# S5 input-projection matmuls: a half-swapped copy of u, so that real and imaginary parts use different row groups

A Trainium2 kernel in raw Bass, reviewed for correctness before it was run.

## The reference

~~~python
import math
import jax, jax.numpy as jnp
from jax import lax
import numpy as np
D_MODEL = 1024
BATCH = 1
SEQ = 256
DEPTH = 1
N_META = 16
S5_GROUP = 16
S5_GROUPS = 32
S5_WIDTH = S5_GROUP * S5_GROUPS
S5_STATE = 64
DT_MIN = 0.001
DT_MAX = 0.1
HG_HEADS = 4
HG_HEAD_DIM = 128
HG_WIDTH = HG_HEADS * HG_HEAD_DIM
CHUNK = 64
N_BRANCH = 2
IN_WIDTH = S5_WIDTH + 4 * HG_WIDTH + N_BRANCH * D_MODEL
IN_SPLITS = (S5_WIDTH, S5_WIDTH + HG_WIDTH, S5_WIDTH + 2 * HG_WIDTH,
             S5_WIDTH + 3 * HG_WIDTH, S5_WIDTH + 4 * HG_WIDTH)
N_EXPERTS = 32
TOP_K = 4
D_EXPERT = D_MODEL
SWIGLU_ALPHA = 1.702
SWIGLU_LIMIT = 7.0
MOE_BLOCK = 256
EPS = 1e-6
kernel_name = "hybrid_s5_hgrn2_moe_meta"
def rmsnorm(x, gain):
    x32 = x.astype(jnp.float32)
    y = x32 * lax.rsqrt(jnp.mean(x32 * x32, axis=-1, keepdims=True) + EPS)
    return (y * gain.astype(jnp.float32)).astype(x.dtype)
def s5_mixer(u, lam_re, lam_im, log_dt, b_re, b_im, c_re, c_im, d_skip, w_glu):
    f32 = jnp.float32
    bsz, seq_len, _ = u.shape
    u32 = u.astype(f32).reshape(bsz, seq_len, S5_GROUPS, S5_GROUP)
    lam = lax.complex(lam_re.astype(f32), lam_im.astype(f32))
    dt = jnp.exp(log_dt.astype(f32))[:, None]
    lam_bar = jnp.exp(lam * dt)
    b_mat = lax.complex(b_re.astype(f32), b_im.astype(f32))
    b_bar = ((lam_bar - 1.0) / lam)[:, :, None] * b_mat
    bu = jnp.einsum('gph,blgh->blgp', b_bar, u32.astype(jnp.complex64))
    a = jnp.broadcast_to(lam_bar, bu.shape)
    def combine(left, right):
        a_l, b_l = left
        a_r, b_r = right
        return a_r * a_l, a_r * b_l + b_r
    _, states = lax.associative_scan(combine, (a, bu), axis=1)
    c_mat = lax.complex(c_re.astype(f32), c_im.astype(f32))
    y = jnp.real(jnp.einsum('ghp,blgp->blgh', c_mat, states)) + d_skip.astype(f32) * u32
    y = jax.nn.gelu(y.reshape(bsz, seq_len, S5_WIDTH))
    return y * jax.nn.sigmoid(y @ w_glu.astype(f32))
def hgrn2_mixer(q, fpre, v, g, lb, gn_gain):
    f32 = jnp.float32
    bsz, seq_len, _ = q.shape
    f = lb + (1.0 - lb) * jax.nn.sigmoid(fpre.astype(f32))
    logf = jnp.log(f)
    k = 1.0 - f
    q = jax.nn.silu(q.astype(f32))
    v = v.astype(f32)
    pad = CHUNK - N_META
    def to_chunks(t):
        t = jnp.pad(t, ((0, 0), (pad, 0), (0, 0)))
        n_chunks = t.shape[1] // CHUNK
        t = t.reshape(bsz, n_chunks, CHUNK, HG_HEADS, HG_HEAD_DIM)
        return t.transpose(1, 0, 3, 2, 4)
    qc, kc, vc, lc = to_chunks(q), to_chunks(k), to_chunks(v), to_chunks(logf)
    bc = jnp.cumsum(lc, axis=3)
    causal = jnp.tril(jnp.ones((CHUNK, CHUNK), dtype=bool))[:, :, None]
    def step(state, inp):
        qi, ki, vi, bi = inp
        diff = bi[:, :, :, None, :] - bi[:, :, None, :, :]
        decay = jnp.exp(jnp.where(causal, diff, -jnp.inf))
        scores = jnp.einsum('bhid,bhjd,bhijd->bhij', qi, ki, decay)
        o = scores @ vi + jnp.einsum('bhid,bhde->bhie', qi * jnp.exp(bi), state)
        b_last = bi[:, :, -1:, :]
        state = (jnp.exp(b_last[:, :, 0, :, None]) * state
                 + jnp.einsum('bhjd,bhje->bhde', ki * jnp.exp(b_last - bi), vi))
        return state, o
    s0 = jnp.zeros((bsz, HG_HEADS, HG_HEAD_DIM, HG_HEAD_DIM), f32)
    _, o = lax.scan(step, s0, (qc, kc, vc, bc))
    o = o.transpose(1, 0, 3, 2, 4).reshape(bsz, -1, HG_HEADS, HG_HEAD_DIM)[:, pad:]
    o = o * lax.rsqrt(jnp.mean(o * o, axis=-1, keepdims=True) + EPS)
    o = o.reshape(bsz, seq_len, HG_WIDTH) * gn_gain.astype(f32)
    return o * jax.nn.silu(g.astype(f32))
def moe(xn, w_router, b_router, w_gate_up, b_gate_up, w_down, b_down):
    f32 = jnp.float32
    bsz, seq_len, d = xn.shape
    tokens = xn.reshape(-1, d)
    n_tok = tokens.shape[0]
    logits = (tokens @ w_router + b_router).astype(f32)
    top_logits, top_idx = lax.top_k(logits, TOP_K)
    top_w = jax.nn.softmax(top_logits, axis=-1)
    n_assign = n_tok * TOP_K
    flat_e = top_idx.reshape(-1).astype(jnp.int32)
    flat_tok = jnp.repeat(jnp.arange(n_tok, dtype=jnp.int32), TOP_K)
    flat_w = top_w.reshape(-1)
    order = jnp.argsort(flat_e)
    sorted_e = flat_e[order]
    counts = jnp.bincount(flat_e, length=N_EXPERTS).astype(jnp.int32)
    padded = (counts + MOE_BLOCK - 1) // MOE_BLOCK * MOE_BLOCK
    padded_end = jnp.cumsum(padded)
    padded_start = padded_end - padded
    start = jnp.cumsum(counts) - counts
    rank = jnp.arange(n_assign, dtype=jnp.int32) - start[sorted_e]
    dest = padded_start[sorted_e] + rank
    n_blocks = -(-n_assign // MOE_BLOCK) + N_EXPERTS
    n_rows = n_blocks * MOE_BLOCK
    row_tok = jnp.full((n_rows,), n_tok, dtype=jnp.int32).at[dest].set(flat_tok[order])
    row_w = jnp.zeros((n_rows,), f32).at[dest].set(flat_w[order])
    block_start = jnp.arange(n_blocks, dtype=jnp.int32) * MOE_BLOCK
    block_e = jnp.minimum(jnp.searchsorted(padded_end, block_start, side='right'), N_EXPERTS - 1)
    tokens_pad = jnp.concatenate([tokens, jnp.zeros((1, d), tokens.dtype)], axis=0)
    x_rows = tokens_pad[row_tok].reshape(n_blocks, MOE_BLOCK, d)
    def expert_block(args):
        xb, e = args
        gu = xb @ w_gate_up[e] + b_gate_up[e]
        gate = jnp.minimum(gu[:, ::2], SWIGLU_LIMIT)
        up = jnp.clip(gu[:, 1::2], -SWIGLU_LIMIT, SWIGLU_LIMIT)
        glu = gate * jax.nn.sigmoid(gate * SWIGLU_ALPHA)
        return ((up + 1.0) * glu) @ w_down[e] + b_down[e]
    y_rows = lax.map(expert_block, (x_rows, block_e)).reshape(n_rows, d)
    y = jax.ops.segment_sum(y_rows * row_w[:, None].astype(y_rows.dtype), row_tok,
                            num_segments=n_tok + 1)[:n_tok]
    return y.reshape(bsz, seq_len, d).astype(xn.dtype)
def setup_inputs(seed: int = 0) -> dict:
    key = jax.random.key(seed)
    ks = jax.random.split(key, 32)
    f32 = jnp.float32
    nrm = lambda k, shape, scale: jax.random.normal(k, shape, f32) * scale
    L_ = DEPTH
    x = jax.random.normal(ks[0], (BATCH, SEQ, D_MODEL), f32)
    meta_tokens = nrm(ks[1], (N_META, D_MODEL), 1.0)
    norm1_gain = 1.0 + nrm(ks[2], (L_, D_MODEL), 0.02)
    w_in = nrm(ks[3], (L_, D_MODEL, IN_WIDTH), D_MODEL ** -0.5)
    s5_lambda_re = -0.5 * jnp.exp(nrm(ks[4], (L_, S5_GROUPS, S5_STATE), 0.01))
    s5_lambda_im = (jnp.pi * jnp.arange(S5_STATE, dtype=f32))[None, None, :] + nrm(ks[5], (L_, S5_GROUPS, S5_STATE), 0.01)
    s5_log_dt = jax.random.uniform(ks[6], (L_, S5_GROUPS), f32, math.log(DT_MIN), math.log(DT_MAX))
    s5_b_re = nrm(ks[7], (L_, S5_GROUPS, S5_STATE, S5_GROUP), (2 * S5_GROUP) ** -0.5)
    s5_b_im = nrm(ks[8], (L_, S5_GROUPS, S5_STATE, S5_GROUP), (2 * S5_GROUP) ** -0.5)
    s5_c_re = nrm(ks[9], (L_, S5_GROUPS, S5_GROUP, S5_STATE), (2 * S5_STATE) ** -0.5)
    s5_c_im = nrm(ks[10], (L_, S5_GROUPS, S5_GROUP, S5_STATE), (2 * S5_STATE) ** -0.5)
    s5_d = nrm(ks[11], (L_, S5_GROUPS, S5_GROUP), 1.0)
    s5_w_glu = nrm(ks[12], (L_, S5_WIDTH, S5_WIDTH), S5_WIDTH ** -0.5)
    hgrn_lb_logits = nrm(ks[13], (L_ + 1, HG_WIDTH), 0.1)
    hgrn_norm_gain = 1.0 + nrm(ks[14], (L_, HG_WIDTH), 0.02)
    w_branch_s5 = nrm(ks[15], (L_, S5_WIDTH, D_MODEL), S5_WIDTH ** -0.5)
    w_branch_hgrn = nrm(ks[16], (L_, HG_WIDTH, D_MODEL), HG_WIDTH ** -0.5)
    w_out = nrm(ks[17], (L_, D_MODEL, D_MODEL), D_MODEL ** -0.5)
    norm2_gain = 1.0 + nrm(ks[18], (L_, D_MODEL), 0.02)
    w_router = nrm(ks[19], (L_, D_MODEL, N_EXPERTS), D_MODEL ** -0.5)
    b_router = nrm(ks[20], (L_, N_EXPERTS), 0.01)
    w_gate_up = nrm(ks[21], (L_, N_EXPERTS, D_MODEL, 2 * D_EXPERT), D_MODEL ** -0.5)
    b_gate_up = nrm(ks[22], (L_, N_EXPERTS, 2 * D_EXPERT), 0.01)
    w_down = nrm(ks[23], (L_, N_EXPERTS, D_EXPERT, D_MODEL), D_EXPERT ** -0.5)
    b_down = nrm(ks[24], (L_, N_EXPERTS, D_MODEL), 0.01)
    final_norm_gain = 1.0 + nrm(ks[25], (D_MODEL,), 0.02)
    return {"x": x, "meta_tokens": meta_tokens, "norm1_gain": norm1_gain, "w_in": w_in,
            "s5_lambda_re": s5_lambda_re, "s5_lambda_im": s5_lambda_im, "s5_log_dt": s5_log_dt,
            "s5_b_re": s5_b_re, "s5_b_im": s5_b_im, "s5_c_re": s5_c_re, "s5_c_im": s5_c_im,
            "s5_d": s5_d, "s5_w_glu": s5_w_glu, "hgrn_lb_logits": hgrn_lb_logits,
            "hgrn_norm_gain": hgrn_norm_gain, "w_branch_s5": w_branch_s5, "w_branch_hgrn": w_branch_hgrn,
            "w_out": w_out, "norm2_gain": norm2_gain, "w_router": w_router, "b_router": b_router,
            "w_gate_up": w_gate_up, "b_gate_up": b_gate_up, "w_down": w_down, "b_down": b_down,
            "final_norm_gain": final_norm_gain}
def reference(x, meta_tokens, norm1_gain, w_in, s5_lambda_re, s5_lambda_im, s5_log_dt,
              s5_b_re, s5_b_im, s5_c_re, s5_c_im, s5_d, s5_w_glu, hgrn_lb_logits,
              hgrn_norm_gain, w_branch_s5, w_branch_hgrn, w_out, norm2_gain, w_router, b_router,
              w_gate_up, b_gate_up, w_down, b_down, final_norm_gain):
    f32 = jnp.float32
    bsz = x.shape[0]
    meta = jnp.broadcast_to(meta_tokens[None].astype(x.dtype), (bsz, N_META, D_MODEL))
    h = jnp.concatenate([meta, x], axis=1)
    lower_bounds = jnp.cumsum(jax.nn.softmax(hgrn_lb_logits.astype(f32), axis=0), axis=0)
    for l in range(DEPTH):
        xn = rmsnorm(h, norm1_gain[l])
        proj = xn @ w_in[l]
        u, q, fpre, v, og, gates = jnp.split(proj, IN_SPLITS, axis=-1)
        y_s5 = s5_mixer(u, s5_lambda_re[l], s5_lambda_im[l], s5_log_dt[l], s5_b_re[l], s5_b_im[l],
                        s5_c_re[l], s5_c_im[l], s5_d[l], s5_w_glu[l])
        y_hg = hgrn2_mixer(q, fpre, v, og, lower_bounds[l], hgrn_norm_gain[l])
        gate_s5, gate_hg = jnp.split(jax.nn.sigmoid(gates.astype(f32)), N_BRANCH, axis=-1)
        merged = (gate_s5 * (y_s5 @ w_branch_s5[l].astype(f32))
                  + gate_hg * (y_hg @ w_branch_hgrn[l].astype(f32)))
        h = h + merged.astype(h.dtype) @ w_out[l]
        h = h + moe(rmsnorm(h, norm2_gain[l]), w_router[l], b_router[l], w_gate_up[l],
                    b_gate_up[l], w_down[l], b_down[l])
    y = rmsnorm(h, final_norm_gain)[:, N_META:]
    return y
_drawn_inputs = setup_inputs
def setup_inputs(seed=0):
    import zlib
    import numpy as np
    out = dict(_drawn_inputs(seed))
    spreads = {}
    factors = {'s5_lambda_re': 200.0,
     'hgrn_lb_logits': 3.065,
     'hgrn_norm_gain': 2.841,
     'b_gate_up': 8.0,
     'b_down': 8.0,
     'final_norm_gain': 21.922,
     's5_lambda_im': 27.776,
     's5_log_dt': 31.496,
     's5_b_re': 34.928,
     's5_b_im': 52.752,
     's5_c_re': 27.056,
     's5_c_im': 25.032}
    for name, (base, spread) in spreads.items():
        noise = np.random.default_rng([zlib.crc32(name.encode()), seed]).standard_normal(out[name].shape)
        drawn = base * np.exp(spread * noise) if base else spread * noise
        out[name] = __import__('jax').numpy.asarray(drawn.astype(out[name].dtype))
    for name, factor in factors.items():
        out[name] = (out[name] * factor).astype(out[name].dtype)
    return out
~~~

## The kernel before

This version passed the check below.

Parts that the change does not touch are left out, as marked.

~~~python
from contextlib import ExitStack
import numpy as np
import concourse.bass as bass
from concourse import mybir
F32 = mybir.dt.float32
I32 = mybir.dt.int32
U32 = mybir.dt.uint32
ALU = mybir.AluOpType
ACT = mybir.ActivationFunctionType
AX = mybir.AxisListType.X
P = 128
META, SEQ = 16, 256
TOK = META + SEQ
D = 1024
KD = D // P
W5 = 512
KW = W5 // P
HEADS = 4
STATES = 32 * 64
ST = STATES // P
TT = SEQ // P
E = 32
TOPK = 4
SLOTS = 64
EXTRA = 20
ITEMS = E + EXTRA
UP, DOWN = 4, 2
PIECES = UP + DOWN
PC = 4096
PLACES = 10
HEAD, ROUND = 2, 5
HOME = [4, 5, 2, 3, 8, 9, 6, 7, 0, 1]
RING = 8
EPS = 1e-6
LIMIT = 7.0
LEVELS = [64, 32, 16, 8, 4, 2, 1]
MAGIC = 1.5 * 2.0 ** 23
TWO_PI = 6.2831850
GELU_C = 2 * 0.7978845608028654
C_ID, C_TRI, C_MASK = 0, P, 2 * P
C_T = C_MASK + len(LEVELS) * 64
C_IE = C_T + TOK
C_IS = C_IE + E
C_GC = C_IS + SLOTS
C_GB = C_GC + 4
C_PI = C_GB + 2
C_SEL = C_PI + 1
C_ALL = C_SEL + META
# ... lines 49 to 68 left out
def build(nc, a, out):
    with ExitStack() as ctx:
        def sb(name, shape, dt=F32):
            return ctx.enter_context(nc.sbuf_tensor(name, shape, dt))
        def sem(name):
            return ctx.enter_context(nc.semaphore(name))
# ... lines 75 to 100 left out
        BEYOND = 6144
# ... lines 102 to 121 left out
        kT = at(ringf, 2 * PC + 1024, KW, TOK)
        bT = at(ringf, 2 * PC + 2112, KW, TOK)
        xmn = ringf[0:META, 2 * PC:2 * PC + D]
        xm = ringf[0:META, 2 * PC + 1024:2 * PC + 1024 + D]
        s5r = at(ringf[0:ST], 2 * PC + 2112, 8, P)
        s5q = at(ringf[0:ST], 2 * PC + 3136, 3, P)
        B0 = 3 * PC
        NT = TOK
        work = [at(ringf, B0 + i * NT, NT) for i in range(17)]
        turns, rnd, frac = work[0:2], work[2:4], work[4:6]
        sinT, cosT, rot = work[6:8], work[8:10], work[10:14]
        absf, zre, zim = work[14:17]
        H0 = B0 + 17 * NT
        xre = [at(ringf, H0 + i * SEQ, SEQ) for i in range(8)]
        xim = [at(ringf, H0 + (8 + i) * SEQ, SEQ) for i in range(8)]
        bre = at(ringf, H0, ST, 16)
        bim = at(ringf, H0 + 256, ST, 16)
        bb = [at(ringf, H0 + 512 + 256 * i, ST, 16) for i in range(4)]
        bz = at(ringf, H0 + 1536, 2, 4, P)
        cn = at(ringf, H0 + 2560, 2, 4, 64)
        cz = at(ringf, H0 + 3072, 2, 4, P)
        xs = at(ringf, H0 + 4096, D)
        xs2 = at(ringf, H0 + 5120, D)
        v_parts = xs[:, 0:W5]
        M0 = B0
        y5 = at(ringf, M0, KW, SEQ)
        yt = at(ringf, M0 + 1024, KW, SEQ)
        qe = at(ringf, M0 + 1024, 1024)
        dgs = at(ringf, M0 + 1024, 1024)
        g5 = at(ringf, M0 + 2048, KW, SEQ)
        bc = at(ringf, M0 + 3072, 1024)
        st0 = at(ringf, M0 + 3072, KW, P)
        st1 = at(ringf, M0 + 3584, KW, P)
        kh = at(ringf, M0 + 4096, KW, 144)
        qk = at(ringf, M0 + 5696, 1024)
        stot = at(ringf, M0 + 6720, 8, P)
        khT = at(ringf, M0 + 7744, KW, P)
        sg = at(ringf, M0 + 8720, KW, SEQ)
        osg = at(ringf, M0 + 9744, KW, SEQ)
        eb = at(ringf, M0 + 9744, 1024)
        kc = at(ringf, M0 + 10768, 1024)
        dec = [at(ringf, M0 + 4672, 1024), at(ringf, 2 * PC + 3072, 1024)]
        tmpl = at(rout, 512, 8, 64)
# ... lines 165 to 193 left out
        ps = [ctx.enter_context(nc.psum_tensor(f"ps{i}", [P, 512], F32)) for i in range(8)]
        lg, ex, mask = ([rout[:, 64 * j + 32 * t:64 * j + 32 * t + E] for t in range(TT)] for j in range(3))
        mx = [rout[:, 320 + 8 * t:328 + 8 * t] for t in range(TT)]
        nmx = [rout[:, 336 + t:337 + t] for t in range(TT)]
        den = [rout[:, 338 + t:339 + t] for t in range(TT)]
        ixf = [rout[:, 340 + 4 * t:344 + 4 * t] for t in range(TT)]
        cnt, cx, first = (rout[0:E, 348 + j:349 + j] for j in range(3))
        neg = rout[0:E, 352:352 + P]
        oh = rout[0:E, 480:480 + ITEMS + 2]
        oh_up = [rout[E * g:E * (g + 1), 480:480 + ITEMS + 2] for g in range(1, 4)]
        oh_all = rout[:, 480:480 + ITEMS + 2]
        ohc = rout[0:E, 534:534 + EXTRA]
        j3 = rout[0:E, 576:576 + 3 * EXTRA]
        half = rout[0:1, 636:638]
        slT = rout[0:E, 640:640 + SEQ]
        wtT = rout[0:E, 896:896 + SEQ]
        islot = at(rout, 1152, TT, ITEMS + 2)
        iwt = at(rout, 1264, TT, ITEMS + 2)
        slot, wt = ([table[:, t, 0:E] for t in range(TT)] for table in (islot, iwt))
        s = {}
        for n in """consts xload0 xload1 meta rows ident_in gain1_in gain1_turned gain1_ready s5rows bload cload glu_w branch5_w branchh_w out_w expert_rows
                    router_w router_b lastgain win0 win1 out_stored
                    ones_set xs_ready turned_x xnT_ready turned_m
                    rows_turned s5rows_turned s5cols_ready s5r_exp s5r_ang s5r_sin s5r_v
                    bz_ready b_turned b_laid c_turned c_laid
                    proj proj_free bu bu_free ph rounded sines xs5 ysum
                    gelu_in gelu_sig g5_ready glu_mm glu_sig q_sig og_sig logf
                    kq_ready kc_ready og_gated c_ready decay_in decay_out level_in level_mm level_used diag_mm
                    eb_out kh_in kh_exp kh_ready kh_turned khT_ready st_mm st1_ready stot_ready
                    qe_ready o_mm o2_ready ms_mm yh_ready y5_ready gate_sig br_mm mrg_ready wo_mm
                    x2_ready logit_mm logits_in exped mask_ready
                    rank_mm slot_ready tr_mm cnt_ready start_mm oh_ready item_mm idx_ready
                    rms_out pcol_in inv_m xm_ready ohb_used mixed sum_turned sumT_ready wrt_ready inv_ready count_ready og_used first_slots first_picks diag_ready inv_mm
                    pick_ready gathered xg_ready gate_in gate_sg h_done
                    ct_mm ct_ready ysl_ready comb0 comb1 added1 piece_used w_last xgs_ready xg_turned
                    grow_in down_bias last_sum
                    acol dch ach w_gate w_up ohb_ready h_turned hT_ready w_pickw var_in root_out""".split():
            s[n] = sem(n)
        landed = [sem(f"landed{i}") for i in range(PLACES)]
        x_d = a["x"].rearrange("b (t p) d -> p (b t) d", p=P)
        win_d = a["w_in"].rearrange("l (k p) n -> p (l k) n", p=P)
        gu_d = a["w_gate_up"].rearrange("l e (i p u j) n -> p (l e i) u (j n)", i=UP // 2, p=P, u=2)
        gu2_d = a["w_gate_up"].rearrange("l e (i p j) n -> p (l e i) (j n)", i=UP // 2, p=P)
        dn_d = a["w_down"].rearrange("l e (p i q) n -> p (l e) i (q n)", i=DOWN, p=P)
        dn2_d = a["w_down"].rearrange("l e (p q) n -> p (l e) (q n)", p=P)
        GROUPS = [0, 2, 1, 3, 4, 5, 6, 7, 8]
        NG = len(GROUPS)
        V_GROUP = 3
        SUM_PARTS = (NG, 0)
        PROJ = [(n, m) for n in range(NG) for m in range(3 if GROUPS[n] == V_GROUP else 4)]
        PROJ.insert(PROJ.index((V_GROUP + 1, 1)), SUM_PARTS)
        LOOP_TILES = [(2, 1), (2, 1), (2, 1), (1, 2), (2, 1), (2, 1), (2, 1), (2, 0)]
        def load_piece(q, e, r):
            i, place = r % PIECES, r % PLACES
            if i < UP:
                q.dma_start(home(place).rearrange("p (a n) -> p a n", a=1), gu_d[:, bass.ds(e * (UP // 2) + i // 2, 1), i % 2, :])\
                    .then_inc(landed[place], 16)
            else:
                q.dma_start(home(place).rearrange("p (a n) -> p a n", a=1), dn_d[:, bass.ds(e, 1), i - UP, :])\
                    .then_inc(landed[place], 16)
        def load_pair(q, e, r):
            i, place = r % PIECES, r % PLACES
            src = gu2_d[:, bass.ds(e * (UP // 2) + i // 2, 1), :] if i < UP else dn2_d[:, bass.ds(e, 1), :]
            q.dma_start(home(place, 2).rearrange("p (a n) -> p a n", a=1), src).then_inc(landed[place], 16)
        ALONE = PLACES + ROUND * PIECES
        def in_pair(r):
            return r % (ROUND * PIECES) // 2 != PLACES // 2
        def landing(r, q, last):
            turns = 16 * (r // PLACES + 1)
            if q is None:
                return turns
            if r % 2 == 0:
                return q * (16 * ROUND * PIECES // PLACES) + turns
# ... lines 267 to 272 left out
        def _(sp):
# ... lines 274 to 294 left out
            for r in (0, 1, 2):
                load_piece(sp, 0, r)
            sp.wait_ge(s["og_used"], 1)
            load_piece(sp, 1, 7)
            sp.wait_ge(s["inv_mm"], 1)
            sp.wait_ge(s["br_mm"], 8)
            for r in (3, 4):
# ... lines 302 to 334 left out
            last_round = sp.value_load(idx[0:1, ITEMS + 3:ITEMS + 4], min_val=(E - HEAD) // ROUND - 1, max_val=(ITEMS - HEAD) // ROUND - 1)
            with sp.Fori(1, last_round) as q:
                load_more(q, PLACES, ALONE)
            load_more(last_round, PLACES, ALONE, True)
            load_more(rounds, PLACES, HEAD * PIECES)
            sp.wait_ge(s["piece_used"], rounds * (ROUND * PIECES) + (HEAD * PIECES - PLACES + 1))
            sp.dma_start(fgain, a["final_norm_gain"].rearrange("(o n) -> o n", o=1).to_broadcast([P, D])).then_inc(s["lastgain"], 16)
            for t in range(TT):
                sp.wait_ge(s["w_last"], t + 1)
                sp.dma_start(out.rearrange("b (t p) d -> p (b t) d", p=P)[:, t, :], x2[:, t, :]).then_inc(s["out_stored"], 16)
            sp.wait_ge(s["out_stored"], 16 * TT)
        @block.gpsimd
        def _(pool):
            nc.gpsimd.memset(ones[:, :], 1.0).then_inc(s["ones_set"], 1)
            pr = lambda n, k: a[n].rearrange("l (k p) -> (l k) p", p=P)
            pool.dma_start(xm[:, :], a["meta_tokens"]).then_inc(s["meta"], 16)
            pool.dma_start(prow[0:8, :], pr("norm2_gain", 8)).then_inc(s["rows"], 16)
            pool.dma_start(prow[8:16, :], pr("hgrn_lb_logits", 8)).then_inc(s["rows"], 16)
            pool.dma_start(prow[16:20, :], pr("hgrn_norm_gain", 4)).then_inc(s["rows"], 16)
            pool.dma_start(grow[:, :], a["norm2_gain"].rearrange("l (i c) -> (l i) c", c=4 * P)).then_inc(s["grow_in"], 16)
            pool.dma_start(prow[20:24, :], a["s5_d"].rearrange("l (k g) h -> (l k) (g h)", k=4)).then_inc(s["rows"], 16)
        @block.scalar
        def _(act):
            n_ach = [0]
            def link(ins):
                n_ach[0] += 1
                ins.then_inc(s["ach"], 1)
                act.wait_ge(s["ach"], n_ach[0])
            def f(o, i, fn, **k):
                return nc.scalar.activation(o, i, fn, **k)
            act.dma_start(small[0:ST, 0:2], a["s5_log_dt"].rearrange("l (i g) -> (l i) g", g=2)).then_inc(s["s5rows"], 16)
            act.dma_start(cst[:, 0:P], a["shape_consts"][:, 0:P]).then_inc(s["ident_in"], 16)
            act.dma_start(grow1[:, :], a["norm1_gain"].rearrange("l (k p) -> (l k) p", p=P)).then_inc(s["gain1_in"], 16)
            act.dma_start(s5r[:, 0, :], a["s5_lambda_re"].rearrange("l (i g) p -> (l i) (g p)", g=2)).then_inc(s["s5rows"], 16)
            act.dma_start(s5r[:, 1, :], a["s5_lambda_im"].rearrange("l (i g) p -> (l i) (g p)", g=2)).then_inc(s["s5rows"], 16)
            act.dma_start(cst[:, P:C_ALL], a["shape_consts"][:, P:C_ALL]).then_inc(s["consts"], 16)
            def root(n, v):
                act.wait_ge(s["var_in"], n)
                f(v, v, ACT.Sqrt).then_inc(s["root_out"], 1)
            act.wait_ge(s["s5rows"], 48)
            f(small[0:ST, 2:4], small[0:ST, 0:2], ACT.Exp).then_inc(s["s5r_exp"], 1)
            for t in range(TT):
                root(1 + t, small[:, 4 + t:5 + t])
            act.wait_ge(s["meta"], 16)
            link(f(xmn, xm[:, :], ACT.Square, accum_out=small[0:META, 8:9]))
            f(small[0:META, 8:9], small[0:META, 8:9], ACT.Sqrt, scale=1.0 / D, bias=zero_c[0:META, 2:3]).then_inc(s["root_out"], 1)
            act.wait_ge(s["inv_m"], 1)
            f(xmn, xm[:, :], ACT.Identity, scale=small[0:META, 9:10]).then_inc(s["xm_ready"], 1)
            act.wait_ge(s["gain1_ready"], 1)
            act.wait_ge(s["turned_x"], TT)
            for k in range(4, KD):
                last = f(xnT[:, k, META + P:TOK], ps[3][:, (k - 4) * P:(k - 3) * P], ACT.Identity, scale=gain1[:, k:k + 1])
            last.then_inc(s["xnT_ready"], 1)
            act.wait_ge(s["s5r_ang"], 1)
            f(s5r[:, 6, :], s5r[:, 5, :], ACT.Sin, scale=TWO_PI).then_inc(s["s5r_sin"], 1)
# ... lines 390 to 407 left out
            def proj_copy(dst, rows=P):
                n = n_proj[0]
                n_proj[0] += 1
                act.wait_ge(s["proj"], n + 1)
                f(dst, ps[n % 2][0:rows, 0:dst.free_size()], ACT.Copy).then_inc(s["proj_free"], 1)
            dsts = [uT[:, m, :] for m in range(4)]
            dsts += [kT[:, m, :] for m in range(4)] + [qT[:, m, :] for m in range(4)]
# ... lines 415 to 491 left out
            while dsts:
                next_proj()
            act.wait_ge(s["proj_free"], len(PROJ))
            for b in range(4):
                f(gates[:, 4 * b:4 * b + 4, :], gates[:, 4 * b:4 * b + 4, :], ACT.Sigmoid).then_inc(s["gate_sig"], 1)
# ... lines 497 to 499 left out
            act.wait_ge(s["ms_mm"], 1)
            f(rms[:, 0:8], ps[7][:, 0:8], ACT.Sqrt, scale=1.0 / P, bias=zero_c[:, 2:3]).then_inc(s["rms_out"], 1)
            def lay_sum(n, t, lo, hi, bank):
                act.wait_ge(s["sum_turned"], n)
                f(sumT[:, lo:hi, t * P:(t + 1) * P], ps[bank][:, 0:(hi - lo) * P].rearrange("p (a n) -> p a n", a=hi - lo), ACT.Copy)\
                    .then_inc(s["sumT_ready"], 1)
            def normed(t):
                act.wait_ge(s["inv_ready"], t + 1)
                f(x2[:, t, :], x[:, t, :], ACT.Identity, scale=small[:, 34 + t:35 + t]).then_inc(s["x2_ready"], 1)
            lay_sum(1, 0, 0, 4, 4)
# ... lines 510 to 524 left out
            lay_gathered(0, 6)
            act.wait_ge(s["count_ready"], 1)
            n_items = act.value_load(idx[0:1, ITEMS:ITEMS + 1], min_val=E, max_val=ITEMS)
            def combine_parts(w):
# ... lines 529 to 552 left out
        def _(pe):
# ... lines 554 to 557 left out
            def keep_warm(n, bank=2):
                for _ in range(n):
                    mm(ps[bank][:, 0:P], ones[:, :], ones[:, :], True, True)
            pe.wait_ge(s["ones_set"], 1)
            keep_warm(14, 7)
            pe.wait_ge(s["ident_in"], 16)
# ... lines 564 to 566 left out
            for t in range(TT):
                pe.wait_ge(s["xs_ready"], t + 1)
                for k in range(KD):
                    last = tr(ps[2 * t + k // 4][:, (k % 4) * P:(k % 4 + 1) * P], (xs, xs2)[t][:, k * P:(k + 1) * P])
                last.then_inc(s["turned_x"], 1)
            pe.wait_ge(s["xm_ready"], 1)
            for k in range(KD):
                last = tr(ps[5][:, k * META:(k + 1) * META], xmn[:, k * P:(k + 1) * P], META)
            last.then_inc(s["turned_m"], 1)
            n_proj = [0]
            def proj_tile(n, m):
                q = n_proj[0]
                n_proj[0] += 1
                if (n, m) == SUM_PARTS:
                    pe.wait_ge(s["proj_free"], PROJ.index((V_GROUP, 2)) + 1)
                    mm(ps[q % 2][0:META, :], cst[:, C_SEL:C_SEL + META], v_parts, True, True).then_inc(s["proj"], 1)
                    return
                g = GROUPS[n]
                if m == 0:
                    pe.wait_ge(s["win%d" % (n % 2)], 16 * (n // 2 + 1))
                if q >= 2:
                    pe.wait_ge(s["proj_free"], q - 1)
                for k in range(KD):
                    if g == V_GROUP and m == 2:
                        last = mm(ps[q % 2][32 * (k % 4):32 * (k % 4 + 1), :], xnT[:, k, 0:32], win[n % 2][:, k, :],
                                  k < 4, k >= 4)
                    elif g == V_GROUP:
                        lo, hi = ((META, META + P), (META + P, TOK))[m]
                        last = mm(ps[q % 2][0:hi - lo, :], xnT[:, k, lo:hi], win[n % 2][:, k, :], k == 0, k == KD - 1)
                    else:
                        lo = 0 if g in (0, 2) else META
                        last = mm(ps[q % 2][:, 0:TOK - lo], win[n % 2][:, k, m * P:(m + 1) * P], xnT[:, k, lo:TOK],
                                  k == 0, k == KD - 1)
                last.then_inc(s["proj"], 1)
            def bu(p):
                if p >= 1:
                    pe.wait_ge(s["bu_free"], 2 * p)
                for c in range(2):
                    for j in range(2):
                        i = 2 * p + j
                        r = 32 * (i % 4)
                        last = mm(ps[2 + 2 * j + c][:, 0:TOK], blk[r:r + 32, c, i // 4, :], uT[r:r + 32, i // 4, :], True, True)
                last.then_inc(s["bu"], 1)
            def y_of(t):
                pe.wait_ge(s["xs5"], 4 * t + 4)
                if t == 0:
                    pe.wait_ge(s["c_laid"], 1)
                for c in range(2):
                    for j in range(4):
                        r = 32 * j
                        o = ps[6 + t // 2][r:r + 32, (t % 2) * SEQ:(t % 2 + 1) * SEQ]
                        last = mm(o, blk[:, 2 + c, t, r:r + 32], (xre, xim)[c][(4 * t + j) % 8], c == 0, c == 1)
                last.then_inc(s["ysum"], 1)
            keep_warm(3, 7)
            tiles = list(PROJ)
            def project(n=1):
                for _ in range(n):
                    proj_tile(*tiles.pop(0))
            pe.wait_ge(s["xnT_ready"], 2)
            project()
            pe.wait_ge(s["rows"], 64)
            pe.wait_ge(s["grow_in"], 16)
            pe.wait_ge(s["gain1_ready"], 1)
# ... lines 630 to 642 left out
                for t in range(4):
                    last = tr(ps[2 + c][:, t * P:(t + 1) * P], bz[:, c, t, :])
            last.then_inc(s["b_turned"], 1)
            project()
            pe.wait_ge(s["b_laid"], 1)
            pe.wait_ge(s["proj_free"], 4)
            bu(0)
            pe.wait_ge(s["s5cols_ready"], 1)
            pe.wait_ge(s["c_ready"], 1)
            for c in range(2):
                for t in range(4):
                    last = tr(ps[6 + c][:, t * P:(t + 1) * P], cz[:, c, t, :])
            last.then_inc(s["c_turned"], 1)
            for p in range(ST // 2):
                project(LOOP_TILES[p][0])
                if p >= 2 and p % 2 == 0:
                    y_of(p // 2 - 1)
                if 2 * p + 2 < ST:
                    bu(p + 1)
                project(LOOP_TILES[p][1])
            y_of(ST // 4 - 1)
            project(3)
            pe.wait_ge(s["kq_ready"], 1)
            pe.wait_ge(s["kc_ready"], 1)
            for j in range(8):
                last = mm(ps[4 + j // 4][:, (j % 4) * P:(j % 4 + 1) * P], kc[:, j * P:(j + 1) * P],
                          qT.rearrange("p a b -> p (a b)")[:, j * P:(j + 1) * P], j % 4 == 0, j % 4 == 3)
            last.then_inc(s["diag_mm"], 1)
            pe.wait_ge(s["kh_ready"], 1)
            pe.wait_ge(s["gelu_in"], 1)
            for h in range(HEADS):
                tr(ps[6][0:META, h * P:(h + 1) * P], kh[:, h, 0:META])
                last = tr(ps[7][:, h * P:(h + 1) * P], kh[:, h, META:META + P])
            last.then_inc(s["kh_turned"], 1)
            def level(n):
                m = LEVELS[n]
                pe.wait_ge(s["level_in"], n + 1)
                if n >= 2:
                    pe.wait_ge(s["level_used"], n - 1)
                for j in range(8):
                    col = qk[:, j * P:(j + 1) * P]
                    right = col.rearrange("p (b m) -> p b m", m=2 * m)[:, :, m:2 * m]
                    last = mm(ps[2 + n % 2][:, j * 64:(j + 1) * 64], col, right, j == 0, j == 7)
# ... lines 686 to 734 left out
            pe.wait_ge(s["y5_ready"], 1)
            pe.wait_ge(s["proj_free"], len(PROJ))
            pe.wait_ge(s["level_used"], 7)
            branch(0, 0)
# ... lines 739 to 742 left out
            branch(0, 1)
            pe.wait_ge(s["diag_ready"], 1)
            for b in range(2):
                last = mm(ps[6 + b][:, :], ones[:, :], dgs[:, 512 * b:512 * b + 512], True, True)
            last.then_inc(s["inv_mm"], 1)
            branch(0, 2)
            branch(0, 3)
# ... lines 750 to 759 left out
            def turn_sum(n, t, lo, hi, bank):
                pe.wait_ge(s["mixed"], n)
                for k in range(lo, hi):
                    last = tr(ps[bank][:, (k - lo) * P:(k - lo + 1) * P], x[:, t, k * P:(k + 1) * P])
                last.then_inc(s["sum_turned"], 1)
            def logits(t, lo, hi, ready):
                pe.wait_ge(s["sumT_ready"], ready)
                for k in range(lo, hi):
                    last = mm(ps[(1, 5)[t]][:, 0:E], sumT[:, k, t * P:(t + 1) * P], wrt[:, k, :], k == 0, k == KD - 1)
# ... lines 769 to 780 left out
            times_w_out(1, 512, 768, 3)
            pe.wait_ge(s["wrt_ready"], 1)
            logits(0, 0, 8, 2).then_inc(s["logit_mm"], 1)
            turn_sum(3, 1, 0, 4, 6)
# ... lines 785 to 787 left out
            pe.wait_ge(s["mask_ready"], 1)
            mm(ps[1][:, 64:64 + E], tri, mask[0], True, True).then_inc(s["rank_mm"], 1)
            turn_sum(5, 1, 6, 8, 4)
            logits(1, 4, 6, 4)
            keep_warm(1)
            logits(1, 6, 8, 5).then_inc(s["logit_mm"], 1)
            pe.wait_ge(s["first_picks"], 1)
            pe.wait_ge(s["x2_ready"], 1)
            gather_part(0)
            keep_warm(4)
            pe.wait_ge(s["mask_ready"], 2)
            mm(ps[5][:, 64:64 + E], tri, mask[1], True, False)
            mm(ps[5][:, 64:64 + E], ones[:, :], mask[0], False, True).then_inc(s["rank_mm"], 1)
            for t in range(TT):
                last = mm(ps[3][0:E, 0:1], mask[t], ones[:, 0:1], t == 0, t == TT - 1)
# ... lines 803 to 808 left out
            def slots_in_rows():
# ... lines 810 to 815 left out
                mm(ps[3][0:E, 1:2], tri[0:E, 0:E], cx, True, True)
                mm(ps[3][0:1, 2:3], ones[0:E, 0:1], cx, True, True).then_inc(s["start_mm"], 1)
            def further_items():
                pe.wait_ge(s["oh_ready"], 1)
                further = oh[:, E:ITEMS]
                for t in range(TT):
# ... lines 822 to 824 left out
                    mm(o[:, 64:64 + EXTRA], wtT[:, t * P:(t + 1) * P], further, True, True)
                mm(ps[7][0:1, 0:EXTRA], cst[0:E, C_PI:C_PI + 1], further, True, True).then_inc(s["item_mm"], 1)
            def gather(w, bank):
                pe.wait_ge(s["pick_ready"], w + 1)
# ... lines 829 to 854 left out
            def item(m, q=None, last_round=False):
# ... lines 856 to 866 left out
                for b in range(2):
                    for h in range(2):
                        rows = slice(E * (2 * b + h), E * (2 * b + h + 1))
                        last = mm(ps[b][SLOTS * h:SLOTS * (h + 1), :], ohb[rows, :], bgu[rows, :], True, False)
                last.then_inc(s["ohb_used"], 1)
                for i in range(UP):
                    piece = place(i).rearrange("p (j b c h x) -> p j b h c x", j=2, b=2, h=2, x=8)
# ... lines 874 to 905 left out
            for m in range(HEAD + ROUND):
                item(m)
            pe.wait_ge(s["count_ready"], 1)
            n_rounds = pe.value_load(idx[0:1, ITEMS + 2:ITEMS + 3], min_val=(E - HEAD) // ROUND, max_val=(ITEMS - HEAD) // ROUND)
            last_round = pe.value_load(idx[0:1, ITEMS + 3:ITEMS + 4], min_val=(E - HEAD) // ROUND - 1, max_val=(ITEMS - HEAD) // ROUND - 1)
# ... lines 911 to 917 left out
        def _(dve):
            n_dch = [0]
            V = nc.vector
# ... lines 921 to 924 left out
            def tt(o, i0, i1, op):
                return V.tensor_tensor(out=o, in0=i0, in1=i1, op=op)
            def ts(o, i, s1, s2, op0, op1=None):
                return V.tensor_scalar(o, i, s1, s2, op0, op1) if op1 is not None else V.tensor_scalar(o, i, s1, None, op0)
            def stt(o, i0, sc, i1, op0, op1):
# ... lines 930 to 932 left out
            MU, AD, SU = ALU.mult, ALU.add, ALU.subtract
# ... lines 934 to 937 left out
            for t in range(TT):
                dve.wait_ge(s["xload%d" % t], 16)
                link(V.tensor_tensor_reduce((xs, xs2)[t], x[:, t, :], x[:, t, :], 1.0, 0.0, MU, AD, small[:, 4 + t:5 + t]))
                ts(small[:, 4 + t:5 + t], small[:, 4 + t:5 + t], 1.0 / D, EPS, MU, AD).then_inc(s["var_in"], 1)
            for t in range(TT):
                dve.wait_ge(s["root_out"], t + 1)
                link(V.reciprocal(small[:, 6 + t:7 + t], small[:, 4 + t:5 + t]))
                ts((xs, xs2)[t], x[:, t, :], small[:, 6 + t:7 + t], None, MU).then_inc(s["xs_ready"], 1)
            dve.wait_ge(s["gain1_turned"], 1)
            V.tensor_copy(gain1, ps[6][:, 0:8]).then_inc(s["gain1_ready"], 1)
            dve.wait_ge(s["root_out"], 3)
            V.reciprocal(small[0:META, 9:10], small[0:META, 8:9]).then_inc(s["inv_m"], 1)
            R = lambda j: s5r[:, j, :]
            R2 = lambda j: s5r[:, j, :].rearrange("p (g n) -> p g n", g=2)
# ... lines 952 to 955 left out
            for t in range(TT):
                dve.wait_ge(s["turned_x"], t + 1)
                for b in range(2 - t):
                    tt(xnT[:, 4 * b:4 * b + 4, META + t * P:META + (t + 1) * P],
                       ps[2 * t + b][:, :].rearrange("p (a n) -> p a n", a=4), wide(gain1[:, 4 * b:4 * b + 4], P), MU)
            dve.wait_ge(s["turned_m"], 1)
            tt(xnT[:, :, 0:META], ps[5][:, 0:KD * META].rearrange("p (a n) -> p a n", a=KD), wide(gain1, META), MU)\
                .then_inc(s["xnT_ready"], 1)
            link(tt(R2(3), R2(1), dt2, MU))
            link(ts(R(6), R(3), float(1 / (2 * np.pi)), MAGIC, MU, AD))
# ... lines 966 to 971 left out
            link(ts(R(5), R(3), float(1 / (2 * np.pi)), 0.5, MU, ALU.min))
            ts(R(5), R(5), -0.5, None, ALU.max).then_inc(s["s5r_ang"], 1)
            dve.wait_ge(s["s5r_exp"], 2)
            dve.wait_ge(s["s5r_sin"], 2)
# ... lines 976 to 986 left out
            link(tt(q3, R(6), R(1), MU))
            link(tt(q2, q2, q3, AD))
            link(tt(R(2), q2, q1, MU))
            tt(q2, R(6), R(0), MU)
            link(tt(q3, R(7), R(1), MU))
            link(tt(q2, q2, q3, SU))
            tt(R(3), q2, q1, MU).then_inc(s["s5r_v"], 1)
            dve.wait_ge(s["rows_turned"], 1)
            V.tensor_copy(pcol[:, 8:40], ps[6][:, 8:40]).then_inc(s["pcol_in"], 1)
            dve.wait_ge(s["s5rows_turned"], 1)
            V.tensor_copy(s5c[:, :, :], ps[7][:, 0:4 * ST].rearrange("p (a n) -> p a n", a=4)).then_inc(s["s5cols_ready"], 1)
            dve.wait_ge(s["s5cols_ready"], 1)
            dve.wait_ge(s["bload"], 32)
            dve.wait_ge(s["consts"], 16)
            cr, ci = wide(s5c[:, 2, :], 16), wide(s5c[:, 3, :], 16)
            tt(bb[0], bre, cr, MU)
            tt(bb[1], bim, ci, MU)
            tt(bb[2], bre, ci, MU)
            link(tt(bb[3], bim, cr, MU))
            tt(bb[0], bb[0], bb[1], SU)
            link(tt(bb[2], bb[2], bb[3], AD))
            for c in range(2):
                for g in range(2):
                    o = bz[:, c, :, :].rearrange("p t (i g h) -> p (t i) g h", i=4, g=2)[:, :, g, :]
                    last = ts(o, bb[2 * c], cst[:, C_GB + g:C_GB + g + 1], None, MU)
            last.then_inc(s["bz_ready"], 1)
            dve.wait_ge(s["pcol_in"], 1)
            tt(small[:, 16:20], pcol[:, 20:24], pcol[:, 16:20], SU).then_inc(s["acol"], 1)
            def mark(ins):
                n_dch[0] += 1
                ins.then_inc(s["dch"], 1)
                return n_dch[0]
            def after(n):
                dve.wait_ge(s["dch"], n)
            def fraction(i):
                dve.wait_ge(s["ph"], i + 1)
                if i >= 2:
                    dve.wait_ge(s["sines"], i - 1)
                stt(frac[i % 2], rnd[i % 2], MAGIC, turns[i % 2], SU, SU).then_inc(s["rounded"], 1)
            fraction(0)
            dve.wait_ge(s["b_turned"], 1)
            for c in range(2):
                last = V.tensor_copy(blk[:, c, :, :], ps[2 + c][:, :].rearrange("p (a n) -> p a n", a=4))
            last.then_inc(s["b_laid"], 1)
            fraction(1)
            z = slice(META, TOK)
# ... lines 1033 to 1072 left out
            kc3 = kc.rearrange("p (a n) -> p a n", a=KW)
            dve.wait_ge(s["ones_set"], 1)
            dve.wait_ge(s["logf"], 1)
            for h in range(HEADS):
# ... lines 1077 to 1168 left out
            for b in range(2):
                dve.wait_ge(s["o2_ready"], b + 1)
                last = tt(orn[:, 512 * b:512 * b + 512], ps[4 + b][:, :],
                          ogT[:, 2 * b:2 * b + 2, :].rearrange("p a b -> p (a b)"), MU)
            last.then_inc(s["og_used"], 1)
            def merge(br, b):
                dve.wait_ge(s["gate_sig"], 2 * br + 2)
# ... lines 1176 to 1179 left out
            link(merge(0, 0))
            dve.wait_ge(s["rms_out"], 1)
            link(V.reciprocal(rms[:, 8:16], rms[:, 0:8]))
            tt(dgs.rearrange("p (a n) -> p a n", a=8), wide(rms[:, 8:16], P), ident.unsqueeze(1).to_broadcast([P, 8, P]), MU)\
                .then_inc(s["diag_ready"], 1)
            merge(0, 1)
            dve.wait_ge(s["inv_mm"], 1)
            for b in range(2):
                tt(yh[:, 2 * b:2 * b + 2, :], orn[:, 512 * b:512 * b + 512].rearrange("p (a n) -> p a n", a=2),
# ... lines 1189 to 1210 left out
            def add_mixers(n, t, lo, hi, bank):
                dve.wait_ge(s["wo_mm"], n)
                tt(x[:, t, lo:hi], ps[bank][:, 0:hi - lo], x[:, t, lo:hi], AD).then_inc(s["mixed"], 1)
            def second_norm(t):
                link(V.tensor_tensor_reduce(x2[:, t, :], x[:, t, :], x[:, t, :], 1.0, 0.0, MU, AD, small[:, 32 + t:33 + t]))
                ts(small[:, 32 + t:33 + t], small[:, 32 + t:33 + t], 1.0 / D, EPS, MU, AD).then_inc(s["var_in"], 1)
            def inverse(t):
                dve.wait_ge(s["root_out"], 4 + t)
                V.reciprocal(small[:, 34 + t:35 + t], small[:, 32 + t:33 + t]).then_inc(s["inv_ready"], 1)
            def chosen(t):
                dve.wait_ge(s["inv_ready"], t + 1)
                dve.wait_ge(s["logit_mm"], t + 1)
                link(stt(lg[t], ps[(1, 5)[t]][:, 0:E], small[:, 34 + t:35 + t], brt, MU, AD))
# ... lines 1224 to 1228 left out
                V.tensor_reduce(mask[t], hit.rearrange("p k e -> p e k"), AX, AD).then_inc(s["mask_ready"], 1)
                ts(nmx[t], mx[t][:, 0:1], -1.0, None, MU).then_inc(s["logits_in"], 1)
            def slots_of(t):
                link(stt(slot[t], mask[t], 4096.0, ps[(1, 5)[t]][:, 64:64 + E], MU, AD))
# ... lines 1233 to 1238 left out
            dve.wait_ge(s["router_w"], 16)
            tt(wrt, wrt, wide(gain2, E), MU).then_inc(s["wrt_ready"], 1)
            dve.wait_ge(s["router_b"], 16)
            add_mixers(1, 0, 0, 512, 0)
            add_mixers(2, 0, 512, 1024, 1)
            dve.wait_ge(s["mixed"], 2)
            second_norm(0)
            inverse(0)
# ... lines 1247 to 1249 left out
            add_mixers(5, 1, 768, 1024, 0)
            dve.wait_ge(s["mixed"], 5)
            second_norm(1)
            dve.wait_ge(s["mask_ready"], 1)
# ... lines 1254 to 1374 left out
_INS = ["x", "meta_tokens", "norm1_gain", "w_in", "s5_lambda_re", "s5_lambda_im", "s5_log_dt", "s5_b_re",
# ... lines 1376 to 1378 left out
def kernel(**inputs):
# ... lines 1380 to 1385 left out
    for n, v in arrays.items():
        feeds[f"in_{n}"] = v
        views[n] = nc.dram_tensor(f"in_{n}", v.shape, mybir.dt.from_np(v.dtype), kind="ExternalInput").ap()
    out = nc.dram_tensor("out_0", (1, SEQ, D), F32, kind="ExternalOutput").ap()
# ... lines 1390 to 1393 left out
~~~

## The change

The S5 stage issues four 32-row matmuls per step, and the real and imaginary matmuls of one tile used the same row group of the array. The change keeps a second copy of `uT` in `uR` with the two partition halves swapped, and lays the imaginary B block rotated by 64 rows. The four matmuls of a step then occupy four different row groups and can overlap. The copy is made by GpSimd-issued DMAs as each `uT` tile is finished, and one projection tile moves ahead of the last `y_of` to fill the tensor engine.

~~~diff
--- before.py
+++ after.py
@@ -139,8 +139,9 @@
         bb = [at(ringf, H0 + 512 + 256 * i, ST, 16) for i in range(4)]
         bz = at(ringf, H0 + 1536, 2, 4, P)
         cn = at(ringf, H0 + 2560, 2, 4, 64)
         cz = at(ringf, H0 + 3072, 2, 4, P)
+        uR = at(ringf, H0 + 6144, KW, TOK)
         xs = at(ringf, H0 + 4096, D)
         xs2 = at(ringf, H0 + 5120, D)
         v_parts = xs[:, 0:W5]
         M0 = B0
@@ -212,9 +213,9 @@
         slot, wt = ([table[:, t, 0:E] for t in range(TT)] for table in (islot, iwt))
         s = {}
         for n in """consts xload0 xload1 meta rows ident_in gain1_in gain1_turned gain1_ready s5rows bload cload glu_w branch5_w branchh_w out_w expert_rows
                     router_w router_b lastgain win0 win1 out_stored
-                    ones_set xs_ready turned_x xnT_ready turned_m
+                    ones_set u_moved xs_ready turned_x xnT_ready turned_m
                     rows_turned s5rows_turned s5cols_ready s5r_exp s5r_ang s5r_sin s5r_v
                     bz_ready b_turned b_laid c_turned c_laid
                     proj proj_free bu bu_free ph rounded sines xs5 ysum
                     gelu_in gelu_sig g5_ready glu_mm glu_sig q_sig og_sig logf
@@ -222,9 +223,9 @@
                     eb_out kh_in kh_exp kh_ready kh_turned khT_ready st_mm st1_ready stot_ready
                     qe_ready o_mm o2_ready ms_mm yh_ready y5_ready gate_sig br_mm mrg_ready wo_mm
                     x2_ready logit_mm logits_in exped mask_ready
                     rank_mm slot_ready tr_mm cnt_ready start_mm oh_ready item_mm idx_ready
-                    rms_out pcol_in inv_m xm_ready ohb_used mixed sum_turned sumT_ready wrt_ready inv_ready count_ready og_used first_slots first_picks diag_ready inv_mm
+                    rms_out pcol_in inv_m xm_ready ohb_used mixed sum_turned sumT_ready wrt_ready inv_ready count_ready og_used first_picks diag_ready inv_mm
                     pick_ready gathered xg_ready gate_in gate_sg h_done
                     ct_mm ct_ready ysl_ready comb0 comb1 added1 piece_used w_last xgs_ready xg_turned
                     grow_in down_bias last_sum
                     acol dch ach w_gate w_up ohb_ready h_turned hT_ready w_pickw var_in root_out""".split():
@@ -241,9 +242,9 @@
         V_GROUP = 3
         SUM_PARTS = (NG, 0)
         PROJ = [(n, m) for n in range(NG) for m in range(3 if GROUPS[n] == V_GROUP else 4)]
         PROJ.insert(PROJ.index((V_GROUP + 1, 1)), SUM_PARTS)
-        LOOP_TILES = [(2, 1), (2, 1), (2, 1), (1, 2), (2, 1), (2, 1), (2, 1), (2, 0)]
+        LOOP_TILES = [(2, 1), (2, 1), (2, 1), (1, 2), (2, 1), (2, 1), (2, 1), (3, 0)]
         def load_piece(q, e, r):
             i, place = r % PIECES, r % PLACES
             if i < UP:
                 q.dma_start(home(place).rearrange("p (a n) -> p a n", a=1), gu_d[:, bass.ds(e * (UP // 2) + i // 2, 1), i % 2, :])\
@@ -352,8 +353,12 @@
             pool.dma_start(prow[8:16, :], pr("hgrn_lb_logits", 8)).then_inc(s["rows"], 16)
             pool.dma_start(prow[16:20, :], pr("hgrn_norm_gain", 4)).then_inc(s["rows"], 16)
             pool.dma_start(grow[:, :], a["norm2_gain"].rearrange("l (i c) -> (l i) c", c=4 * P)).then_inc(s["grow_in"], 16)
             pool.dma_start(prow[20:24, :], a["s5_d"].rearrange("l (k g) h -> (l k) (g h)", k=4)).then_inc(s["rows"], 16)
+            for m in range(KW):
+                pool.wait_ge(s["proj_free"], m + 1)
+                for h in range(2):
+                    pool.dma_start(uR[64 * h:64 * (h + 1), m, :], uT[64 * (1 - h):64 * (2 - h), m, :]).then_inc(s["u_moved"], 16)
         @block.scalar
         def _(act):
             n_ach = [0]
             def link(ins):
@@ -598,15 +603,17 @@
                         last = mm(ps[q % 2][:, 0:TOK - lo], win[n % 2][:, k, m * P:(m + 1) * P], xnT[:, k, lo:TOK],
                                   k == 0, k == KD - 1)
                 last.then_inc(s["proj"], 1)
             def bu(p):
+                pe.wait_ge(s["u_moved"], 32 * (p // 2 + 1))
                 if p >= 1:
                     pe.wait_ge(s["bu_free"], 2 * p)
                 for c in range(2):
                     for j in range(2):
                         i = 2 * p + j
-                        r = 32 * (i % 4)
-                        last = mm(ps[2 + 2 * j + c][:, 0:TOK], blk[r:r + 32, c, i // 4, :], uT[r:r + 32, i // 4, :], True, True)
+                        r = 32 * ((i + 2 * c) % 4)
+                        last = mm(ps[2 + 2 * j + c][:, 0:TOK], blk[r:r + 32, c, i // 4, :], (uT, uR)[c][r:r + 32, i // 4, :],
+                                  True, True)
                 last.then_inc(s["bu"], 1)
             def y_of(t):
                 pe.wait_ge(s["xs5"], 4 * t + 4)
                 if t == 0:
@@ -660,9 +667,9 @@
                 if 2 * p + 2 < ST:
                     bu(p + 1)
                 project(LOOP_TILES[p][1])
             y_of(ST // 4 - 1)
-            project(3)
+            project(2)
             pe.wait_ge(s["kq_ready"], 1)
             pe.wait_ge(s["kc_ready"], 1)
             for j in range(8):
                 last = mm(ps[4 + j // 4][:, (j % 4) * P:(j % 4 + 1) * P], kc[:, j * P:(j + 1) * P],
@@ -1004,12 +1011,14 @@
             tt(bb[2], bre, ci, MU)
             link(tt(bb[3], bim, cr, MU))
             tt(bb[0], bb[0], bb[1], SU)
             link(tt(bb[2], bb[2], bb[3], AD))
-            for c in range(2):
-                for g in range(2):
-                    o = bz[:, c, :, :].rearrange("p t (i g h) -> p (t i) g h", i=4, g=2)[:, :, g, :]
-                    last = ts(o, bb[2 * c], cst[:, C_GB + g:C_GB + g + 1], None, MU)
+            for g in range(2):
+                keep = cst[:, C_GB + g:C_GB + g + 1]
+                ts(bz[:, 0, :, :].rearrange("p t (i g h) -> p (t i) g h", i=4, g=2)[:, :, g, :], bb[0], keep, None, MU)
+                for e in range(2):
+                    last = ts(bz[:, 1, :, :].rearrange("p t (e i g h) -> p t e i g h", e=2, i=2, g=2)[:, :, 1 - e, :, g, :],
+                              bb[2].rearrange("p (t e i) h -> p t e i h", e=2, i=2)[:, :, e, :, :], keep, None, MU)
             last.then_inc(s["bz_ready"], 1)
             dve.wait_ge(s["pcol_in"], 1)
             tt(small[:, 16:20], pcol[:, 20:24], pcol[:, 16:20], SU).then_inc(s["acol"], 1)
             def mark(ins):
~~~

## The check

The check is the build for the chip, then a run in the instruction-level simulator with its race detector on. The run must end, and the outputs must be finite and agree with the reference within bounds. The ways it can end:

A. it passes
B. a data race: two accesses to the same memory (SBUF, PSUM or DRAM) that nothing orders, a PSUM bank conflict among them
C. a semaphore race: a wait that different increments can meet, or an increment or clear that is not ordered with a wait and can change what the wait sees
D. deadlock or hang: instructions wait on each other for ever, whether the build finds the cycle, the simulator stops, or the run times out
E. NaN or inf turns up in an output or on the way
F. wrong values: finite, but they differ from the reference by more than the check allows
G. a read of memory that was never written or still holds another tile's data, or an access out of bounds
H. the build refuses the kernel: no space, an operand or instruction that the hardware rules do not allow, or a check of the builder such as low-precision accumulation
I. the chip stops the program with an error

## The review, before the run

**Index algebra, safe.** `uR[64 * h:64 * (h + 1)]` takes `uT[64 * (1 - h):64 * (2 - h)]`, so row r of `uR` is row (r+64)%128 of `uT`. For c=1, `r = 32 * ((i + 2 * c) % 4)` therefore selects `uT` rows 32*(i%4).

The weights match. `bz[:, 1]` is written at `1 - e` from `bb[2]` at `e`, which moves each 32-column block by 64 before the transpose. Both operands have shape [p, 4, 2, 16], and (g, e) covers all 128 columns. The C half of `blk` is untouched.

**PSUM, safe.** One `bu(p)` writes banks 2, 4, 3 and 5, one row group per bank. Reuse is held by `bu_free`, as before. Operand start partitions agree at 0/32/64/96.

**Space.** H0 = 12288 + 17·272 = 16912, so `uR` covers 23056..24144. `xs2` ends at 23056. `kc` is M0+10768 = 23056..24080, so `uR` lies exactly over `kc` plus 64 columns.
- The `kc` code on VectorE follows the S5 section, whose scans need the last `bu`. VectorE's own use of `kc` therefore comes after PE has read `uR`, and the write of `kc` likely does too.
- Apart from `home(1)` of the expert ring, no visible buffer uses 24080..24144, and place 6 starts at 24576.
- The lines that write `kc` are not shown, so a small doubt remains.

**Source of the copy, safe.** `pool.wait_ge(s["proj_free"], m + 1)` follows ScalarE's ordered copies. `dsts` begins with the four `uT` tiles and PROJ begins with (0,0..3). The reads are ordered after the writes, and all of `uR` is written.

**Deadlock, unlikely.**
- GpSimd has nothing queued behind these DMAs, and PE issues four projections before `bu(0)`.
- The loop total rises from 23 to 24 and the tail falls from 3 to 2, so all 36 tiles are still issued.
- Tile 27 now precedes `y_of(3)` and needs `proj_free` 26. That is the copy of tile 25, which has no visible dependence on `ysum` 4.

**Removed `first_slots`.** No visible use remains. A hidden use would stop the build.

**Least trusted: `u_moved`.** Eight DMAs each add 16 to this one semaphore, for a total of 128. GpSimd never waits for one DMA to land before it issues the next; it waits only for `proj_free`. PE waits at partial totals with `pe.wait_ge(s["u_moved"], 32 * (p // 2 + 1))`: 32 for p=0,1, 64 for p=2,3, 96 for p=4,5 and 128 for p=6,7.

`bu(0)` comes after `pe.wait_ge(s["proj_free"], 4)`, so by then GpSimd may have issued all eight DMAs. The value 32 is meant to say that both halves of m=0 landed. It can equally be reached by (m=0,h=0) plus (m=1,h=0), or by single-engine increments from several DMAs. Then `uR[64:96, 0]` or `uR[96:128, 0]` may be unwritten when PE reads it.

The waits at 64 and 96 have the same defect. Only 128 names a unique set of increments.

The Trainium skill's DMA page says that DMAs in flight sharing a semaphore can satisfy an earlier threshold before the earlier transfer lands, and that one queue gives no completion order. Projection spacing probably makes the landings come in order in time, but no instruction states that order.

The rest of the kernel avoids this pattern. `rows` is awaited at its full 64 and `s5rows` at its full 48. The x tiles use `xload0`/`xload1`, the windows `win0`/`win1`, and the ring one `landed` semaphore per place.

A race detector that treats DMA completions as unordered should report the first wait in `bu(0)`. Values would probably be right otherwise. The pass case is a detector that treats one queue as first-in, first-out. Waiting for 128 in every `bu`, or giving each m its own semaphore, would close it.

A 26, B 8, C 56, D 3, E 1, F 2, G 2, H 2, I 0.

Forecast: C

## The result

The version failed with a semaphore race.

~~~text
SemaphoreRace: PE (I-1294) waits for semaphore $124 u_moved >= 32, which can be met by Pool (I-744) (incremented it to 16), Pool (I-745) (incremented it to 32) and also by Pool (I-751) (incremented it to 96), Pool (I-753) (incremented it to 112): on hardware the wait may pass after either.
~~~

## The repair

A later version passed the same check. Against the failing version:

~~~diff
--- before.py
+++ after.py
@@ -350,18 +350,20 @@
             pr = lambda n, k: a[n].rearrange("l (k p) -> (l k) p", p=P)
             pool.dma_start(xm[:, :], a["meta_tokens"]).then_inc(s["meta"], 16)
             pool.dma_start(prow[0:8, :], pr("norm2_gain", 8)).then_inc(s["rows"], 16)
             pool.dma_start(prow[8:16, :], pr("hgrn_lb_logits", 8)).then_inc(s["rows"], 16)
             pool.dma_start(prow[16:20, :], pr("hgrn_norm_gain", 4)).then_inc(s["rows"], 16)
             pool.dma_start(grow[:, :], a["norm2_gain"].rearrange("l (i c) -> (l i) c", c=4 * P)).then_inc(s["grow_in"], 16)
             pool.dma_start(prow[20:24, :], a["s5_d"].rearrange("l (k g) h -> (l k) (g h)", k=4)).then_inc(s["rows"], 16)
             for m in range(KW):
                 pool.wait_ge(s["proj_free"], m + 1)
+                if m:
+                    pool.wait_ge(s["u_moved"], 32 * m)
                 for h in range(2):
                     pool.dma_start(uR[64 * h:64 * (h + 1), m, :], uT[64 * (1 - h):64 * (2 - h), m, :]).then_inc(s["u_moved"], 16)
         @block.scalar
         def _(act):
             n_ach = [0]
             def link(ins):
                 n_ach[0] += 1
                 ins.then_inc(s["ach"], 1)
                 act.wait_ge(s["ach"], n_ach[0])
@@ -471,19 +473,19 @@
             act.wait_ge(s["logf"], 1)
             f(kT[:, :, 0:META], kT[:, :, 0:META], ACT.Identity, scale=-1.0, bias=ones[:, 0:1]).then_inc(s["kc_ready"], 1)
             def decay_exp(n):
                 act.wait_ge(s["decay_in"], n + 1)
                 f(dec[n % 2], dec[n % 2], ACT.Exp).then_inc(s["decay_out"], 1)
             next_proj()
             act.wait_ge(s["kh_in"], 1)
             f(kh, kh, ACT.Exp).then_inc(s["kh_exp"], 1)
             decay_exp(0)
-            next_proj(2)
+            next_proj()
             act.wait_ge(s["gelu_in"], 1)
             f(yt, yt, ACT.Sigmoid, scale=GELU_C).then_inc(s["gelu_sig"], 1)
             decay_exp(1)
             act.wait_ge(s["og_gated"], 1)
             f(eb, bc, ACT.Exp).then_inc(s["eb_out"], 1)
             next_proj()
             decay_exp(2)
             decay_exp(3)
             act.wait_ge(s["kq_ready"], 1)
~~~

## Which parts matter

Each of these was run through the same check:

- only the part of the repair at lines 359 to 359 (from `for h in range(2):`) of the failing version: deadlocked ("DeadlockException: Deadlock detected! / simulate(): machine quiescent with 8 timeline(s) still parked — deadlock: /   core 0 I-1060: parked on SemWait { wait: SyncWait { sync_type: semaphore, id: 141, ant_name: Some("proj"), wait_mode: sem_ge_imm, wait_value: Some(32), wait_reg: None }, receive_overhead_ns: 8 }")
- only the part of the repair at lines 480 to 480 (from `next_proj(2)`) of the failing version: failed with a semaphore race, as before

## Why

**The reported race.** The new GpSimd loop issues eight DMAs, for m = 0..3 and h = 0..1. Each ends in `.then_inc(s["u_moved"], 16)`, for a total of 128. Before each pair GpSimd waits only for `pool.wait_ge(s["proj_free"], m + 1)`, which says that the source column of `uT` is ready. Nothing waits for an earlier pair to land.

PE waits at partial totals: `pe.wait_ge(s["u_moved"], 32 * (p // 2 + 1))`. `bu(0)` also follows `pe.wait_ge(s["proj_free"], 4)`, so GpSimd is free by then to have issued all four pairs.

The tool's values fit this. The increments to 16 and 32 are the first and second DMAs, the two halves of m = 0. The increment to 96 is the sixth DMA (m = 2, h = 1), and the one to 112 is the seventh (m = 3, h = 0). Any two of these in flight can bring the count to 32, so the wait does not prove that column 0 of `uR` is complete.

**What removes it.** The repair adds `if m:` and `pool.wait_ge(s["u_moved"], 32 * m)` ahead of each later pair. A new pair now starts only when all earlier pairs have landed. Each of 32, 64 and 96 then has one possible set of contributors. This is a cure: PE's waits are unchanged and now mean what they need to mean. Without this part the race remains, as the run of the other part alone shows.

**A second fault behind it.** With only the GpSimd wait added, the run deadlocked with I-1060 parked on `proj` at 32. That number lies between Pool's I-753 and PE's I-1294, and the scalar block stands between those two blocks. So the waiter is most likely ScalarE's `act.wait_ge(s["proj"], n + 1)` with n = 31. The repair answers by turning `next_proj(2)` into `next_proj()`, just before ScalarE waits for `gelu_in`.

The change raised the last entry of `LOOP_TILES` from `(2, 0)` to `(3, 0)` and cut PE's tail from `project(3)` to `project(2)`. PE's total up to the end of the tail is therefore unchanged.

ScalarE's printed lines do not show how its loop counts copies. If that loop takes its count from `LOOP_TILES` too, it now copies one tile more. If its count matched PE's tail before the change, it then needs one tile beyond that tail before it reaches the `gelu_in` wait and `decay_exp(1)`. PE's later projections come after the tail, behind waits that may depend on later ScalarE steps. The repair makes exactly one copy fewer at that point, which fits.

**What stays open.**
- The use of `LOOP_TILES` on ScalarE is inferred.
- The exact PE wait that closes the cycle is not shown.
- The printed deadlock message shows one of eight parked timelines.
- The added GpSimd wait alone does not explain the deadlock, because the full repair keeps it and passes.

**Not involved.** The place of `uR`, the row rotation in `bu`, the rotated `bz` writes and the removal of `first_slots` are all unchanged in the version that passed.

## On a chip

The race could do harm on a chip: the Trainium skill's page "DMA: Bandwidth & Descriptors" states that DMAs in flight on one semaphore can satisfy an earlier threshold before the earlier transfer has landed, so PE could multiply by rows of `uR` that are not yet written. How often the timing would allow it is not shown. The mismatch of projection counts would hang a chip as well, if the reading of the code above is right; no chip run is shown.

## The review in hindsight

The forecast was right. The deciding step was to set eight increments of 16 against partial waits and to note that "GpSimd never waits for one DMA to land before it issues the next". The check of `bu(0)` against `proj_free` 4 showed that all eight could be in flight.

There is a real flaw under "Deadlock, unlikely". "The loop total rises from 23 to 24 and the tail falls from 3 to 2" balances PE against itself only. The consumer of those tiles is ScalarE. The review asked what one of its copies depends on, but not how many copies it makes before each wait. `LOOP_TILES` is defined in `build`, outside the PE block, so it may serve both engines. Any use of it on ScalarE lies in omitted lines, so the cycle could not be proved. It still deserved the status of an open doubt rather than a closed one.

For "PE issues four projections before `bu(0)`", only two such calls are printed. That there are at least four follows from `pe.wait_ge(s["proj_free"], 4)` in the earlier version, which passed, but the exact number does not.

"Values would probably be right otherwise" speaks of values and is not refuted, but it says nothing of whether the run ends: with the GpSimd wait added and nothing else, it did not. The two remedies offered for the race change no projection count, so by the reading above they would not have removed the deadlock either (not run).

## What to carry to other kernels

When several DMAs add to one semaphore and a consumer waits at a partial total, look for a line that keeps the later DMAs from being issued until the earlier ones have landed. Without one, the partial total does not say which transfers have landed; consider the full total or a semaphore per transfer. When a change moves tiles between stages of a pipelined engine, recount the other engine's copies up to each blocking wait as well as the producer's total. A first reported fault can hide a second, so run a repair to the end before calling it complete.
